# A change to a kernel

A Trainium2 kernel in raw Bass. Each change is traced through the code before it is run; then its result is given, and at the end why.

## The inputs

From the reference program:

~~~python
D_MODEL = 1024
BATCH = 1
SEQ = 256
DEPTH = 2
N_MEM = 256
HEAD_DIM = 64
MIX_WIDTH = D_MODEL
MEM_HEADS = 4
MEM_WIDTH = MEM_HEADS * HEAD_DIM
MAIN_WIDTH = MIX_WIDTH - MEM_WIDTH
SB_HEADS = MAIN_WIDTH // HEAD_DIM
CONV_WIDTH = 3
D_FF = -(-8 * D_MODEL // (3 * 256)) * 256
N_A_LAYERS = DEPTH // 2
N_B_LAYERS = DEPTH - N_A_LAYERS
BLOCK_Q = 128
EPS = 1e-6
CHUNK = 64
N_META = 16
Q_BLOCK = 128
N_MIXERS = 3
NEG_INF = -1e30
REL_BUCKETS = 32
REL_MAX_DIST = 128
REL_HEADS = 16
D_FF_2 = 2816
A_HEADS = 8
A_HD = 64
A_VD = 2 * A_HD
B_HEADS = 16
B_Q_RANK = 256
B_KV_RANK = 256
B_VD = 64
IDX_HEADS = 8
IDX_DIM = 64
TOPK_MAX = 256
C_Q_HEADS = 16
C_KV_HEADS = 2
C_GROUP = C_Q_HEADS // C_KV_HEADS
C_HD = 64
WINDOW = 128
WINDOW_CHUNKS = -(-WINDOW // CHUNK)
C_BEHIND = WINDOW_CHUNKS * CHUNK
_drawn_inputs = setup_inputs
def setup_inputs(seed=0):
    out = dict(first_inputs(seed))
    for name, value in second_inputs(seed + 1).items():
        if name != "x":
            out[name + "_2"] = value
    return out
def setup_inputs(seed=0):
    import zlib
    import numpy as np
    out = dict(_drawn_inputs(seed))
    spreads = {}
    factors = {'kv_norm': 2.742, 'mem_norm': 5.979, 'b_q_norm_2': 8.0}
    for name, (base, spread) in spreads.items():
        noise = np.random.default_rng([zlib.crc32(name.encode()), seed]).standard_normal(out[name].shape)
        drawn = base * np.exp(spread * noise) if base else spread * noise
        out[name] = __import__('jax').numpy.asarray(drawn.astype(out[name].dtype))
    for name, factor in factors.items():
        out[name] = (out[name] * factor).astype(out[name].dtype)
    return out
~~~

## The kernel

This version passes the check below. Parts that the changes do not touch are left out, as marked.

~~~python
from contextlib import ExitStack
import numpy as np
import concourse.bass as bass
from concourse import mybir
F32 = mybir.dt.float32
F32R = mybir.dt.float32r
ACT = mybir.ActivationFunctionType
ALU = mybir.AluOpType
AX = mybir.AxisListType
P = 128
D = 1024
KT = D // P
SEQ = 256
META = 16
TOK = META + SEQ
REAL = slice(META, TOK)
ALL = slice(0, TOK)
F = 2816
FT = F // P
HD = 64
MAIN = 768
MT = MAIN // P
MEM = 256
EPS = 1e-6
HEADS = 16
NEG = -1e30
TAKEN = -3e38
TOPK = 64
SLOT = 3 * KT * P
SPAN = 2 * TOK - 1
KEYS_A = META + P
QA, QB = slice(META, META + P), slice(META + P, TOK)
# ... lines 33 to 38 stand in the diff
           (-2, -2, 2), (-1, -1, 1), (0, 0, 0), (1, 1, 17), (2, 2, 18), (3, 3, 19), (4, 4, 20), (5, 5, 21),
           (6, 6, 22), (7, 7, 23), (8, 11, 24), (12, 15, 25), (16, 22, 26), (23, 31, 27), (32, 45, 28),
           (46, 63, 29), (64, 90, 30), (91, 271, 31)]
G_MIX, G_KV, G_MEM, G_FFN, G_FINAL, G_FFN1, G_LNMIX, G_FFN2 = 0, 16, 24, 32, 48, 56, 72, 88
G_FIRST = G_FFN
G_CONV, G_LATENT, G_BQ = 104, 122, 126
G_REBASE = P
class Stage:
    def __init__(self, name, count, dmas, size):
        self.name, self.count, self.dmas, self.size, self.first = name, count, dmas, size, None
class Chunks:
    def __init__(self, stages):
        self.stages, self.at, self.landed = stages, [], []
        total = [0, 0]
        for st in stages:
            st.first = len(self.at)
            for i in range(st.count):
                g = len(self.at)
                total[g % 2] += 16 * st.dmas if g > 1 else 0
                self.at.append((st, i))
                self.landed.append(total[g % 2])
def plan():
    triple = KT * P * 3
    names = [("mem0", 2, 3, triple), ("conv", MT, 3, triple), ("wo0", 4, 2, 2 * KT * P),
             ("up0", FT, 1, 2 * KT * P), ("down0", KT, 1, F),
             ("mem1", 2, 3, triple), ("stick", MT, 3, triple), ("wo1", 4, 2, 2 * KT * P),
             ("up1", FT, 1, 2 * KT * P), ("down1", KT, 1, F),
             ("up2", FT, 1, 2 * KT * P), ("down2", KT, 1, F),
             ("diff", 8, 3, triple), ("wo2", 4, 2, 2 * KT * P),
             ("up3", FT, 1, 2 * KT * P), ("down3", KT, 1, F),
             ("up4", FT, 1, 2 * KT * P), ("down4", KT, 1, F),
# ... lines 70 to 73 left out
def two_blocks(nc, A, out):
    st, chunks = plan()
    ctx = ExitStack()
    def sb(name, shape, dt=F32, where=ctx):
        return where.enter_context(nc.sbuf_tensor(name, shape, dt))
    def sem(name):
        return ctx.enter_context(nc.semaphore(name))
    with ctx:
# ... lines 82 to 98 left out
        vis = sb("vis", [P, LOGB])
        with ExitStack() as one:
            mg_hi, mg_lo = sb("mg_hi", [P, KT, MEM], F32R, one), sb("mg_lo", [P, KT, MEM], F32R, one)
            kv_hi, kv_lo = sb("kv_hi", [P, KT, SEQ], F32R, one), sb("kv_lo", [P, KT, SEQ], F32R, one)
            rstd_m = sb("rstd_m", [P, MEM], F32, one)
            with ExitStack() as ph:
                act1_both = sb("act1_both", [P, 2, FT, SEQ], F32R, ph)
                pair1 = sb("pair1", [P, 2, 2, SEQ], F32, ph)
                gate1, up1 = pair1[:, 0, :, :], pair1[:, 1, :, :]
            with ExitStack() as ph:
                xin, memin = sb("xin", [P, 2, D], F32, ph), sb("memin", [P, 2, D], F32, ph)
                metain = sb("metain", [META, D], F32, ph)
                vecs, vecs2 = sb("vecs", [P, P], F32, ph), sb("vecs2", [4, P], F32, ph)
            with ExitStack() as ph:
                qkv = sb("qkv", [P, 2, 3, SEQ], F32, ph)
                cu, cy = sb("cu", [P, 2, SEQ + 2], F32, ph), sb("cy", [P, 2, SEQ], F32, ph)
                vn, pm, ptm = sb("vn", [P, 2, P], F32, ph), sb("pm", [P, 4, MEM], F32, ph), sb("ptm", [P, 2, 2 * SEQ], F32, ph)
                nm1, sm1, rs1 = (sb(n, [P, 4], F32, ph) for n in ("nm1", "sm1", "rs1"))
                zm, sl = (sb(n, [P, 2, 384], F32, ph) for n in ("zm", "sl"))
                spl_hi, spl_lo = (sb(n, [P, 2, 384], F32R, ph) for n in ("spl_hi", "spl_lo"))
                tri_r, ones_r = (sb(n, [P, P], F32R, ph) for n in ("tri_r", "ones_r"))
                causal = sb("causal", [P, 384], F32, ph)
                row_sq = sb("row_sq", [P, 2, D], F32, ph)
                row_sums, row_sum = sb("row_sums", [P, 2, 2], F32, ph), sb("row_sum", [P, 2], F32, ph)
                diag = sb("diag", [P, 2, 2, P], F32, ph)
                rbT, brow = sb("rbT", [HEADS, 32], F32, ph), sb("brow", [HEADS, SPAN], F32, ph)
        bias = sb("bias", [P, HEADS, LOG])
        with ExitStack() as ph:
            act2_both = sb("act2_both", [P, 2, FT, TOK], F32R, ph)
            pair2 = sb("pair2", [P, 2, 2, TOK], F32, ph)
# ... lines 129 to 138 stand in the diff
        with ExitStack() as ph:
            kk = sb("kk", [P, 2, TOK], F32, ph)
            kk_hi, kk_lo = sb("kk_hi", [P, 2, TOK], F32R, ph), sb("kk_lo", [P, 2, TOK], F32R, ph)
            cq_hi, cq_lo = sb("cq_hi", [P, 2, SEQ], F32R, ph), sb("cq_lo", [P, 2, SEQ], F32R, ph)
            kid, wi, top = sb("kid", [P, TOK], F32, ph), sb("wi", [P, 2, 8], F32, ph), sb("top", [P, 2, 8], F32, ph)
            rel, score, vb = sb("rel", [P, 2, LOGB], F32, ph), sb("score", [P, LOGB], F32, ph), sb("vb", [P, 3, D], F32, ph)
            lq, rq = sb("lq", [P, 4], F32, ph), sb("rq", [P, 2, 4], F32, ph)
            bpt0, pair_rows = sb("bpt0", [P, SEQ], F32, ph), sb("pair_rows", [2 * META, 2], F32, ph)
            with ExitStack() as sub:
                ck, cks = (sb(n, [P, 2, TOK], F32, sub) for n in ("ck", "cks"))
                qi = sb("qi", [P, 4, SEQ], F32, sub)
                cq, cqs = (sb(n, [P, 2, SEQ], F32, sub) for n in ("cq", "cqs"))
                kd, kds, rck = (sb(n, [P, TOK], F32, sub) for n in ("kd", "kds", "rck"))
                rcq, rkd = sq[:, 0, :], sq[:, 1, :]
                wiT = sb("wiT", [8, SEQ], F32, sub)
                ckn = sb("ckn", [P, 2, TOK], F32, sub)
                ckn_hi, ckn_lo = (sb(n, [P, 2, META + TOK], F32R, sub) for n in ("ckn_hi", "ckn_lo"))
            with ExitStack() as sub:
                qs = sb("qs", [P, 2, 4, SEQ], F32, sub)
                bl = sb("bl", [P, 3, LOGB, 2], F32, sub)
                bnm, bsm, brs = (sb(n, [P, 2, 2, 2], F32, sub) for n in ("bnm", "bsm", "brs"))
                bpt = sb("bpt", [P, 2, 384], F32, sub)
        ot = bias[:, 0:5, :].rearrange("p h c -> p (h c)")[:, 0:2 * D].rearrange("p (t n) -> p t n", n=D)
        gated_sq, gated_ssq = gate1, up1[:, 0, :]
        meta_sq, meta_ssq = up1[:, 1, 0:KT * META], up1[:, 1, KT * META:KT * META + META]
        final_rstd, input_ssq = sq[:, 0, :], sq[:, 1, :]
        bank = ctx.enter_context(nc.psum_tensor("bank", [P, 8, 512], F32))
        scratch = nc.dram_tensor("bias_rows", [HEADS, SPAN], F32, kind="Internal").ap()
        skewed = nc.dram_tensor("bias_copies", [P, HEADS, SPAN], F32, kind="Internal").ap()
        landed = [sem(f"landed{s}") for s in range(2)]
# ... lines 169 to 200 left out
        a_sq, a_sums, a_rms, a_qk, a_vt, a_v = (sem(n) for n in ("a_sq", "a_sums", "a_rms", "a_qk", "a_vt", "a_v"))
        a_logits, a_max, a_exp, a_pd, a_turned, a_pt = (sem(n) for n in ("a_logits", "a_max", "a_exp", "a_pd", "a_turned", "a_pt"))
        a_o, a_osq, a_osum, a_orms, a_oy = (sem(n) for n in ("a_o", "a_osq", "a_osum", "a_orms", "a_oy"))
# ... lines 204 to 212 left out
        padded, a_sq_hi, a_sq_lo = sem("padded"), sem("a_sq_hi"), sem("a_sq_lo")
# ... lines 214 to 307 left out
        def _(sp):
# ... lines 309 to 337 left out
            def pack_squares(c):
                sp.wait_ge(b_sq, rows_squared(c))
                for e, rows in enumerate((slice(0, HD), slice(HD, P))):
                    for piece, source in ((1, rows), (3, slice(HD - rows.start, P - rows.start))):
                        sp.dma_start(qs[rows, c % 2, piece, :], qs[source, c % 2, 2 * e, :]).then_inc(b_rows, 16)
# ... lines 343 to 390 left out
            def load_bias(i):
                for col, q0, rows in ((COL_A, META, P), (COL_B, META + P, P), (COL_M, 0, META)):
                    windows = bass.AP(skewed.tensor, TOK - 1 - q0, [[HEADS * SPAN - 1, rows], [SPAN, HEADS], [1, width(col)]])
                    sp.dma_start(bias[0:rows, bass.ds(2 * i, 2), col], windows[:, bass.ds(2 * i, 2), :]).then_inc(bias_in, 16)
# ... lines 395 to 438 left out
        def _(gp):
            steps = [0]
            def settle(ins):
                steps[0] += 1
                ins.then_inc(g_step, 1)
                gp.wait_ge(g_step, steps[0])
            def split(g, a, b):
                slot, t = g % 2, slice(a, b)
                gp.wait_ge(head_ready, g + 1)
                return gp.tensor_tensor(w_lo[slot][:, t], raw[slot][:, t], w_hi[slot][:, t].bitcast(F32), ALU.subtract)
# ... lines 449 to 498 left out
            def split_uv():
                gp.wait_ge(uv_hi_ready, 1)
                gp.tensor_tensor(uv_lo[:, :, :, :], uv[:, :, :, :], uv_hi[:, :, :, :].bitcast(F32), ALU.subtract).then_inc(uv_ready, 1)
# ... lines 502 to 518 left out
            gp.tensor_tensor(w_lo[1][:, n:2 * n], raw[1][:, n:2 * n], w_hi[1][:, n:2 * n].bitcast(F32),
                             ALU.subtract).then_inc(second_rest[1], 1)
# ... lines 521 to 529 left out
            def feed_forward(f):
                with gp.Fori(0, FT // 2) as i:
                    for s in range(2):
# ... lines 533 to 538 left out
                        gp.tensor_tensor(tile(f.lo, c, f.act_cols), up, tile(f.hi, c, f.act_cols).bitcast(F32),
                                         ALU.subtract).then_inc(act_ready, 1)
# ... lines 541 to 547 left out
            def split_chunks(layer):
                for c in SHARED[layer]:
                    g = st[f"mem{layer}"].first + c
                    gp.wait_ge(rest_ready, g)
                    if layer and c >= 4:
                        t = slice(0, KT * P)
                        gp.wait_ge(stick_head, c - 3)
                        gp.tensor_tensor(w_lo[g % 2][:, t], raw[g % 2][:, t], w_hi[g % 2][:, t].bitcast(F32), ALU.subtract)
                        split(g, KT * P, place(g)[0].size).then_inc(rest_ready, 1)
                    else:
                        split(g, 0, place(g)[0].size).then_inc(rest_ready, 1)
            split_chunks(0)
            sums(2)
            gp.wait_ge(rows_stored, 16)
            feed_forward(ffns[0])
            gp.wait_ge(weights_used, st["mem1"].first)
            gp.tensor_copy(tri_r[:, :], tri[:, :])
            gp.tensor_copy(ones_r[:, :], ones[:, :]).then_inc(stick_consts, 1)
            settle(gp.memset(causal[:, :], 0.0))
            gp.affine_select(out=causal[:, 0:SEQ], in_=causal[:, 0:SEQ], compare_op=ALU.is_gt, fill=NEG, base=0,
                             pattern=[[1, SEQ]], channel_multiplier=-1)
            gp.affine_select(out=causal[:, SEQ:384], in_=causal[:, SEQ:384], compare_op=ALU.is_gt, fill=NEG, base=0,
                             pattern=[[1, P]], channel_multiplier=-1).then_inc(stick_consts, 1)
            split_chunks(1)
            gp.wait_ge(y_ready, 2 * KT)
            gp.memset(bias[:, :, COL_M], 0.0).then_inc(bias_cleared, 1)
            sums(4)
            feed_forward(ffns[1])
            g, n = st["up2"].first + 2, KT * P
            gp.wait_ge(rest_ready, g)
            split(g, n, 3 * n // 2)
            gp.wait_ge(gate_rest, ffns[2].acts + 3)
            split(g, 3 * n // 2, 2 * n).then_inc(rest_ready, 1)
# ... lines 581 to 588 stand in the diff
                split(g, n, 2 * n)
                gp.wait_ge(tile_rest, first_tiles(st["diff"], c))
                split(g, 2 * n, 3 * n).then_inc(rest_ready, 1)
            g = st["wo2"].first + 1
            gp.wait_ge(tile_head, 5)
            gp.tensor_tensor(w_lo[g % 2][:, 0:n], raw[g % 2][:, 0:n], w_hi[g % 2][:, 0:n].bitcast(F32), ALU.subtract).then_inc(wo2_tile, 1)
            sums(8)
            feed_forward(ffns[3])
            for r in range(2):
                gp.dma_start(uv[:, r, :, :], A["b_w_uv_2"][0][:, r * P:(r + 1) * P, :].rearrange("h p n -> p h n")).then_inc(uv_in, 16)
            feed_forward(ffns[4])
            gp.wait_ge(weights_used, st["win"].first + 1)
            gp.memset(bpt0[:, :], 0.0)
            gp.memset(vb[:, 0, :], 0.0).then_inc(padded, 1)
            def add_squares(c):
                gp.wait_ge(drained, st["uq"].first + c + 1)
                gp.tensor_tensor(qs[:, c % 2, 0:4:2, :], qs[:, c % 2, 0:4:2, :], qs[:, c % 2, 1:4:2, :], ALU.add).then_inc(b_sq, 1)
            def add_rows(c):
                gp.wait_ge(b_rows, 64 * (c - PACK_FROM + 1))
                gp.tensor_tensor(qs[:, c % 2, 1, :], qs[:, c % 2, 1, :], qs[:, c % 2, 3, :], ALU.add).then_inc(b_sq, 1)
            gp.wait_ge(i_ckn_hi, 1)
            for e in range(2):
                t = slice(e, 2 * META, 2)
                gp.tensor_tensor(ckn_lo[:, :, t], ckn[:, :, 0:META], ckn_hi[:, :, t].bitcast(F32), ALU.subtract)
            t = slice(2 * META, META + TOK)
            gp.tensor_tensor(ckn_lo[:, :, t], ckn[:, :, REAL], ckn_hi[:, :, t].bitcast(F32), ALU.subtract).then_inc(i_low_keys, 1)
            gp.wait_ge(rest_ready, st["uq"].first + 1)
            split(st["uq"].first + 1, 0, st["uq"].size).then_inc(rest_ready, 1)
            for c in range(2):
                add_squares(c)
# ... lines 619 to 621 left out
            gp.tensor_tensor(kk_lo[:, :, :], kk[:, :, :], kk_hi[:, :, :].bitcast(F32), ALU.subtract).then_inc(i_low_keys, 1)
# ... lines 623 to 640 left out
        def _(act):
            steps = [0]
            def settle(ins):
                steps[0] += 1
                ins.then_inc(a_step, 1)
                act.wait_ge(a_step, steps[0])
# ... lines 647 to 798 left out
            def diff_mixer():
                first = st["diff"].first
                def tiles_head(c, t, signal):
                    g = first + c
                    act.wait_ge(landed[g % 2], chunks.landed[g])
                    act.wait_ge(weights_used, g - 1)
                    act.activation(w_hi[g % 2][:, t], raw[g % 2][:, t], ACT.Copy).then_inc(signal, 1)
                def head_of_output(b):
                    act.wait_ge(a_oy, b + 1)
                    act.activation(y_hi[:, b, :], oy[:, :], ACT.Copy).then_inc(y_hi_ready, 1)
                def output_tile_head(q, signal):
                    g, t = first + 9, slice(q * KT * P, (q + 1) * KT * P)
                    act.wait_ge(landed[g % 2], chunks.landed[g])
                    act.wait_ge(weights_used, g - 1)
                    act.activation(w_hi[g % 2][:, t], raw[g % 2][:, t], ACT.Copy).then_inc(signal, 1)
                def squares(i):
                    act.wait_ge(parts_read, 2 * mixer_order(st["diff"], i) + 2)
                    if i:
                        act.wait_ge(a_sq_lo, i)
                        act.wait_ge(a_sums, i)
                    act.activation(asq[:, :, :], aqkv[:, i % 2, 0:2, :], ACT.Square).then_inc(a_sq, 1)
                for i in range(10):
                    h, b = i - 1, i - 2
                    if 0 <= h < 8:
                        act.wait_ge(a_sums, h + 1)
                        settle(act.activation(qk_norms, qk_norms, ACT.Ln, bias=eps[:, 0:1], scale=1.0 / HD))
                        act.activation(qk_norms, qk_norms, ACT.Exp, scale=-0.5).then_inc(a_rms, 1)
                    if i == 8:
                        output_tile_head(0, tile_head)
                    elif b > 0:
                        head_of_output(b - 1)
                    if 1 <= i < 7:
# ... lines 831 to 838 stand in the diff
                    if 1 <= i < 7:
                        tiles_head(i + 1, slice(KT * P, 3 * KT * P), head_ready)
                    if i == 7:
                        squares(7)
                    if b >= 0:
                        act.wait_ge(a_o, b + 1)
                        act.activation(osq[:, :], bank[:, 5, 0:TOK], ACT.Square).then_inc(a_osq, 1)
                    if 0 <= h < 8:
# ... lines 847 to 854 stand in the diff
                        act.activation(asq_hi[:, :, :], asq[:, :, :], ACT.Copy).then_inc(a_sq_hi, 1)
                    if 0 <= h < 8:
                        act.wait_ge(a_max, h + 1)
                        for t, c in enumerate((COL_A, COL_B, COL_M)):
                            for m in range(2):
                                ins = act.activation(al[:, m, c], al[:, m, c], ACT.Exp, bias=anm[:, t, m:m + 1], accum_out=asm[:, t, m:m + 1])
                        ins.then_inc(a_exp, 1)
                    if b >= 0:
                        act.wait_ge(a_osum, b + 1)
                        settle(act.activation(oln[:, :], bank[:, 3, 0:TOK], ACT.Ln, bias=eps[:, 0:1], scale=1.0 / P))
                        act.activation(oln[:, :], oln[:, :], ACT.Exp, scale=-0.5).then_inc(a_orms, 1)
                    if i == 6:
                        split_ahead(first + 6)
                    if i == 8:
                        tile_ahead(st["wo2"])
                head_of_output(7)
            def values(n):
                act.wait_ge(i_vb, n + 1)
                if n == 0:
                    act.wait_ge(padded, 2)
                    act.wait_ge(rows_paired, 1)
                k, half = width(KEY_TILES[n // 2]), n % 2
                if n < 2:
                    for e in range(2):
                        heads = bank[0:2 * META, VALUE_BANKS[n], :].rearrange("p (h e n) -> p h e n", e=2, n=HD)[:, :, e, :]
                        to = vb[0:2 * META, 0, half * 512:(half + 1) * 512].rearrange("p (h e n) -> p h e n", e=2, n=HD)[:, :, e, :]
                        ins = act.activation(to, heads, ACT.Copy, scale=pair_rows[:, e:e + 1])
                    ins.then_inc(i_vb_out, 1)
                    return
                act.activation(vb[0:k, n // 2, half * 512:(half + 1) * 512], bank[0:k, VALUE_BANKS[n], :], ACT.Copy).then_inc(i_vb_out, 1)
# ... lines 885 to 1120 left out
        def _(v):
            steps = [0]
            def settle(ins):
                steps[0] += 1
                ins.then_inc(v_step, 1)
                v.wait_ge(v_step, steps[0])
            def split(stage, pair, s):
# ... lines 1128 to 1133 left out
                v.tensor_tensor(w_lo[slot][:, 0:n], raw[slot][:, 0:n], w_hi[slot][:, 0:n].bitcast(F32), ALU.subtract).then_inc(rest_ready, 1)
            def split_gate(ups, pair, s):
                slot = (ups.first + s) % 2
                v.wait_ge(gate_head, ups.acts + 2 * pair + s + 1)
                v.tensor_tensor(w_lo[slot][:, GATE], raw[slot][:, GATE], w_hi[slot][:, GATE].bitcast(F32), ALU.subtract).then_inc(gate_rest, 1)
            def split_up(ups, pair, s):
                slot = (ups.first + s) % 2
                v.wait_ge(head_ready, ups.first + 2 * pair + s + 1)
                v.tensor_tensor(w_lo[slot][:, UP], raw[slot][:, UP], w_hi[slot][:, UP].bitcast(F32), ALU.subtract).then_inc(rest_ready, 1)
# ... lines 1143 to 1145 left out
            def prepare(e, d, s, src):
                if prep_targets[e]:
                    v.wait_ge(xg_hi_ready, xg_first[e] + (d // 2 * 2 + 2 if e < 2 else d + 1))
                for t, (hi, lo, gain, cols) in enumerate(prep_targets[e]):
                    ins = v.scalar_tensor_tensor(out=tile(lo, d, cols), in0=src, scalar=column(gains, gain + d),
                                                 in1=tile(hi, d, cols).bitcast(F32), op0=ALU.mult, op1=ALU.subtract)
                    if t == len(prep_targets[e]) - 1:
                        ins.then_inc(xg_ready, 1)
            def tile_ahead(n):
                slot = (outs[n][0].first + 2) % 2
                v.wait_ge(tile_head, (3, 4, 6, 7)[n])
                v.tensor_tensor(w_lo[slot][:, AHEAD], raw[slot][:, 0:KT * P], w_hi[slot][:, AHEAD].bitcast(F32),
                                ALU.subtract).then_inc(tile_rest, 1)
            def first_tile_of(g):
                t = slice(0, KT * P)
                v.wait_ge(diff_head, g - st["diff"].first - 1)
                v.tensor_tensor(w_lo[g % 2][:, t], raw[g % 2][:, t], w_hi[g % 2][:, t].bitcast(F32), ALU.subtract).then_inc(tile_rest, 1)
# ... lines 1163 to 1166 left out
            def split_first_tile(g):
                v.wait_ge(tile_head, g + 1)
                v.tensor_tensor(w_lo[g][:, first_tile], raw[g][:, first_tile], w_hi[g][:, first_tile].bitcast(F32),
                                ALU.subtract).then_inc(tile_rest, 1)
# ... lines 1171 to 1184 left out
            v.tensor_tensor(w_lo[0][:, second_tile_of], raw[0][:, second_tile_of], w_hi[0][:, second_tile_of].bitcast(F32),
                            ALU.subtract).then_inc(second_rest[0], 1)
# ... lines 1187 to 1209 left out
            def lambda_ends():
                v.wait_ge(lam_exp, 1)
                settle(v.tensor_tensor(lam[:, :], edots[:, 0:1], edots[:, 1:2], ALU.subtract))
# ... lines 1213 to 1235 left out
            def stick_chain(u, take):
# ... lines 1237 to 1246 left out
                v.tensor_tensor(spl_lo[:, :, :], soft_tail, spl_hi[:, :, :].bitcast(F32), ALU.subtract).then_inc(s_soft_lo, 1)
                take(1)
                v.wait_ge(s_tails, u + 1)
                v.tensor_tensor(zm[:, :, :], zm[:, :, :], bank[:, 6:8, 0:384], ALU.subtract).then_inc(s_loga, 1)
                take(2)
            def pair_end(y_n, d):
                v.wait_ge(y_hi_ready, y_n + 1)
                v.tensor_tensor(y_lo[:, d, REAL], bank[:, 3, 0:SEQ], y_hi[:, d, REAL].bitcast(F32), ALU.subtract).then_inc(y_ready, 1)
# ... lines 1255 to 1263 left out
            def first_mixers(layer, e):
# ... lines 1265 to 1269 left out
                def take_part(u, p):
                    if u < 2:
                        factor, scale = (rstd_m[:, :], None) if p < 2 else (rstd[:, REAL], HD ** -0.5)
                        take(m, u, p, qkv[:, u % 2, (1, 2, 0)[p], :], bank[:, p, 0:SEQ], factor, scale)
                    elif u < 2 + MT:
                        take(main, u - 2, p, qkv[:, u % 2, p, :], bank[:, p, 0:SEQ], rstd[:, REAL])
                take_part(0, 0)
                take_part(0, 1)
# ... lines 1278 to 1281 left out
                take_part(0, 2)
                if not layer:
                    copy_others()
                for c in range(2 + MT):
                    def next_part(p):
                        take_part(c + 1, p)
# ... lines 1288 to 1293 left out
                        mem_chain(2 * layer + c, next_part, split_next)
                        if not layer:
                            (other_inputs if c == 0 else lambda_ends)()
                        pair_end(y0 + c, 6 + c)
                    elif layer:
                        stick_chain(c - 2, next_part)
                        if c == MT + 1:
                            tile_ahead(1)
                        pair_end(y0 + c, c - 2)
                    else:
                        v.wait_ge(drained, m.first + c + 1)
                        convolve(c - 2)
                        next_part(0)
                        split_next()
                        next_part(1)
                        v.wait_ge(y_hi_ready, y0 + c + 1)
                        v.tensor_tensor(y_lo[:, c - 2, REAL], cy[:, c % 2, :], y_hi[:, c - 2, REAL].bitcast(F32), ALU.subtract).then_inc(y_ready, 1)
                        next_part(2)
                if not layer:
                    tile_ahead(0)
            def diff_mixer():
                stage = st["diff"]
                tiles = tuple(enumerate((COL_A, COL_B, COL_M)))
                v.wait_ge(rstd_ready, 8)
                v.wait_ge(bias_ready, 1)
                def scale_queries_and_keys(h):
                    v.wait_ge(a_rms, h + 1)
                    for m in range(2):
                        ins = v.scalar_tensor_tensor(out=aqkv[:, h % 2, m, :], in0=aqkv[:, h % 2, m, :], scalar=small[:, 1 + m:2 + m],
                                                     in1=qk_norms[:, m, :], op0=ALU.mult, op1=ALU.mult)
                    ins.then_inc(a_qk, 1)
# ... lines 1325 to 1330 stand in the diff
                        if i < 8:
# ... lines 1332 to 1342 stand in the diff
                        elif h == 6:
                            v.wait_ge(rest_ready, stage.first + h + 2)
                            split_ahead(stage.first + h)
                        v.wait_ge(a_logits, h + 1)
                        settle(v.tensor_tensor(al[:, :, :], bank[:, 6:8, 0:LOG], bias[:, h:HEADS:8, :], ALU.add))
                        for t, c in tiles:
                            ins = v.tensor_reduce(anm[:, t, :], al[:, :, c], AX.X, ALU.max, negate=True)
                        ins.then_inc(a_max, 1)
                        if h == 7:
                            rest_of_output(b - 1)
# ... lines 1353 to 1366 stand in the diff
                        for t, c in tiles:
                            ins = v.tensor_scalar(apd[:, c], al[:, 1, c], ars[:, t, 1:2], None, ALU.mult)
                        settle(ins)
                        for t, c in tiles:
                            ins = v.scalar_tensor_tensor(out=apd[:, c], in0=al[:, 0, c], scalar=ars[:, t, 0:1], in1=apd[:, c],
                                                         op0=ALU.mult, op1=ALU.add)
                        ins.then_inc(a_pd, 1)
                    if i == 7:
                        scale_queries_and_keys(7)
                    take_part(2)
                    if i == 9:
                        tile_ahead(2)
                    if b >= 0:
                        v.wait_ge(a_orms, b + 1)
                        v.wait_ge(y_ready, 2 * KT + b)
                        v.scalar_tensor_tensor(out=oy[:, :], in0=bank[:, 5, 0:TOK], scalar=small[:, 0:1], in1=oln[:, :],
                                               op0=ALU.mult, op1=ALU.mult).then_inc(a_oy, 1)
                rest_of_output(7)
            def index():
                win, uqi, uq = st["win"].first, st["uqi"].first, st["uq"].first
                v.wait_ge(rstd_ready, 11)
                v.wait_ge(i_cq_raw, 1)
                v.tensor_tensor(cq[:, :, :], bank[:, 3:5, 0:SEQ], across(rstd[:, REAL], 2), ALU.mult).then_inc(drained, 1)
                v.wait_ge(weights_used, win + 1)
                v.scalar_tensor_tensor(out=wiT[:, :], in0=bank[0:8, 5, REAL], scalar=8 ** -0.5, in1=rstd[0:8, REAL],
                                       op0=ALU.mult, op1=ALU.mult).then_inc(i_w, 1)
                for rows in (0, 32):
                    v.tensor_tensor(kd[rows:rows + 32, :], bank[HD + rows:HD + rows + 32, 5, 0:TOK], rstd[0:32, :], ALU.mult)
                v.tensor_tensor(kd[HD:P, :], bank[HD:P, 5, 0:TOK], rstd[HD:P, :], ALU.mult).then_inc(i_kid, 1)
                split_ahead(win)
# ... lines 1397 to 1402 left out
                v.tensor_tensor(cq_lo[:, :, :], cq[:, :, :], cq_hi[:, :, :].bitcast(F32), ALU.subtract).then_inc(i_cq_ready, 1)
# ... lines 1404 to 1439 left out
            def pick_mixer():
# ... lines 1441 to 1444 left out
                def low_queries(c):
                    hi, lo = late_queries(c)
                    v.wait_ge(drained, first + c + 1)
                    v.tensor_tensor(lo, banks[:, :, P:SEQ], hi.bitcast(F32), ALU.subtract).then_inc(b_q_lo, 1)
# ... lines 1449 to 1469 left out
                for i in range(1, 12):
# ... lines 1471 to 1474 left out
                    if i >= 4:
                        v.wait_ge(y_hi_ready, 3 * KT + i - 3)
                        v.tensor_tensor(y_lo[:, i - 4, REAL], bank[:, 2, HD:HD + SEQ], y_hi[:, i - 4, REAL].bitcast(F32),
                                        ALU.subtract).then_inc(y_ready, 1)
# ... lines 1479 to 1491 left out
            def second_tile(n):
# ... lines 1493 to 1495 left out
                v.tensor_tensor(w_lo[g % 2][:, t], raw[g % 2][:, t], w_hi[g % 2][:, t].bitcast(F32), ALU.subtract).then_inc(rest_ready, 1)
# ... lines 1497 to 1524 left out
            def feed_forward(f, before_last=None):
# ... lines 1526 to 1544 left out
                def split_halves():
                    slot, half = downs.first % 2, F // 2
                    for q, (there, count, signal) in enumerate(((half_head, f.n + 1, half_rest), (head_ready, downs.first + 1, rest_ready))):
                        t = slice(q * half, (q + 1) * half)
                        v.wait_ge(there, count)
                        v.tensor_tensor(w_lo[slot][:, t], raw[slot][:, t], w_hi[slot][:, t].bitcast(F32), ALU.subtract).then_inc(signal, 1)
# ... lines 1551 to 1592 left out
                if e == 5:
                    v.wait_ge(meta_hi, 1)
                    for d in range(KT):
                        v.scalar_tensor_tensor(out=xg_lo[:, d, 0:META], in0=x[:, d, 0:META], scalar=column(gains, G_FFN1 + d),
                                               in1=xg_hi[:, d, 0:META].bitcast(F32), op0=ALU.mult, op1=ALU.subtract)
# ... lines 1598 to 1640 left out
        def _(pe):
# ... lines 1642 to 1678 left out
            def turn(to, src, rows=P):
                return pe.transpose(out=to, in_=src, identity=ident[0:rows, 0:rows])
            pe.wait_ge(ident_ready, 1)
            def fill(n):
                for _ in range(n):
                    turn(bank[:, 6, 0:P], ident[:, :])
            fill(13)
            def turn_inputs(n, src):
                for t in range(2):
                    ins = turn(input_tile(n)[:, t * P:(t + 1) * P], src[:, t, n % KT * P:(n % KT + 1) * P])
                if n % 2:
                    ins.then_inc(turned, 1)
            for half in range(2):
# ... lines 1692 to 1694 left out
                if half == 0:
                    fill(2)
                    pe.wait_ge(vec_first, 48)
                    turn(bank[:, 7, 0:G_FIRST], vecs[0:G_FIRST, :], G_FIRST).then_inc(vecs_turned, 1)
# ... lines 1699 to 1713 left out
            def other_inputs():
                pe.wait_ge(vec_in, 16 * 14)
                pe.wait_ge(x_copied, 2)
                turn(bank[:, 6, 0:P], vecs[:, :])
                turn(bank[:, 6, P:P + 3], vecs2[0:3, :], 3).then_inc(vecs_turned, 1)
                pe.wait_ge(meta_in, 16)
                for d in range(KT):
                    ins = turn(bank[:, 5, d * META:(d + 1) * META], metain[:, d * P:(d + 1) * P], META)
# ... lines 1722 to 1724 left out
            def turn_values(g, q):
                pe.wait_ge(drained, g + 1)
                for t in range(2):
                    ins = turn(bank[:, 6, t * P:(t + 1) * P], qkv[:, q, 2, t * P:(t + 1) * P])
                ins.then_inc(v_turned, 1)
            def mem_steps(u, g, q, mixer, y_n):
# ... lines 1731 to 1737 left out
                def turn_probs():
                    pe.wait_ge(m_probs, u + 1)
                    pe.wait_ge(v_ready, attends("mem", u) + 1)
                    for e in range(2):
                        for t in range(2):
                            for k in range(2):
                                ins = turn(bank[:, 6 + e, k * SEQ + t * P:k * SEQ + (t + 1) * P],
# ... lines 1745 to 1875 left out
                        else:
                            early(layer, p, range(EARLY if p == 2 else EARLY + 1))
                        if u == 0 and layer and p == 0:
                            stats(e)
                        if u == 0 and not layer:
                            (x_turned, lambda: row_stats(1), other_inputs)[p]()
                        if steps[p + 1] and (u, p) != (1, 1):
                            steps[p + 1]()
                    if u < 2:
                        steps = mem_steps(2 * layer + u, g, u % 2, mixer_order(m, u), n)
                    else:
                        steps = stick_steps(u - 2, g, u % 2, mixer_order(main, u - 2), n) if layer and u < 2 + MT else [None] * 4
            def diff_steps(h):
                q = h % 2
                def sums():
                    if h:
                        pe.wait_ge(a_max, h)
                    else:
                        pe.wait_ge(padded, 1)
                    if h == 7:
                        pe.wait_ge(a_sq, 8)
                        for m in range(2):
                            ins = mm(bank[:, 6 + m, 0:TOK], lhsT=halves[:, :], rhs=asq[:, m, :], start=True, stop=True)
                        ins.then_inc(a_sums, 1)
                        return
                    pe.wait_ge(a_sq_lo, h + 1)
                    for m in range(2):
                        mm(bank[:, 6 + m, 0:TOK], lhsT=halves_r[:, :], rhs=asq_hi[:, m, :], start=True, stop=False)
                        ins = mm(bank[:, 6 + m, 0:TOK], lhsT=halves_r[:, :], rhs=asq_lo[:, m, :], start=False, stop=True)
                    ins.then_inc(a_sums, 1)
# ... lines 1906 to 1912 stand in the diff
                def logits():
                    pe.wait_ge(a_qk, h + 1)
                    for col, queries in ((COL_A, QA), (COL_B, QB), (COL_M, slice(0, P))):
                        for m in range(2):
                            ins = mm(bank[:, 6 + m, col], lhsT=aqkv[half(m), q, 0, queries], rhs=aqkv[half(m), q, 1, 0:width(col)],
                                     start=True, stop=True)
# ... lines 1919 to 1940 stand in the diff
                return sums, turn_values, logits, turn_probs, outputs, out_sums
            def diff_mixer():
                stage, steps = st["diff"], [diff_steps(h) for h in range(8)]
                for i in range(8):
                    def part(p, tiles=range(KT)):
                        mixer_part(stage, i, p, xg, ALL, operand(7) if i == 0 and p == 0 else None, tiles)
                        if i == 0 and p == 0:
                            stats(7)
                    sums, turn_values, logits, _, _, _ = steps[i - 1] if i else [None] * 6
                    _, _, _, turn_probs, outputs, out_sums = steps[i - 2] if i > 1 else [None] * 6
                    for step in (lambda: part(0), sums, lambda: part(1), turn_probs,
                                 lambda: part(2, range(4)), logits, turn_values, outputs, lambda: part(2, range(4, KT)), out_sums):
                        if step:
                            step()
                sums, turn_values, logits, turn_probs, outputs, out_sums = steps[7]
                early(2, 0, range(5))
                sums()
                early(2, 1, range(5))
                steps[6][3]()
                logits()
                turn_values()
                steps[6][4]()
                early(2, 2, range(5))
                steps[6][5]()
                for p in range(3):
                    early(2, p, range(5, EARLY))
                early(2, 3, range(4))
                turn_probs()
                early(2, 3, range(4, EARLY))
                outputs()
# ... lines 1971 to 1976 left out
            def index():
# ... lines 1978 to 1994 left out
                for t in range(2):
                    ins = turn(bank[:, 7, t * 8:(t + 1) * 8], wiT[:, t * P:(t + 1) * P], 8)
# ... lines 1997 to 2060 left out
            def pick_steps(c):
# ... lines 2062 to 2101 left out
                def turn_probs():
# ... lines 2103 to 2107 left out
                    for e in range(2):
                        for i, a in enumerate((META, KEYS_A + META, KEYS_A + META + P)):
                            turn(bank[:, 5 + e, i * P:(i + 1) * P], bl[:, c % 3, a:a + P, e])
                    for i, a in enumerate((0, KEYS_A)):
                        ins = turn(bank[0:2 * META, 7, i * P:(i + 1) * P], bl[:, c % 3, a:a + META, :].rearrange("p m e -> p (m e)"))
# ... lines 2113 to 2344 left out
            def output(n):
                for i, d in enumerate(range(KT - LAST, KT) if n else range(KT - LAST)):
                    pe.wait_ge(drained, ffns[5].downs.first + d + 1)
                    for t in range(2):
                        ins = turn(turned_output(n, t)[:, i * P:(i + 1) * P], x[:, d, META + t * P:META + (t + 1) * P])
# ... lines 2350 to 2365 left out
~~~

## The check

Each version is built for the chip and then run in the instruction-level simulator with its race detector on. The run must end, and the outputs must be finite and agree with the reference within bounds. A version can fail by a data race, a semaphore race, a deadlock, NaN or inf, wrong values, a read of memory that it has not written, or a refusal by the build. The simulator fills memory that was never written with NaN and refuses most reads of bytes that still belong to an earlier tile.

## Change 1, to the kernel above

~~~diff
--- before.py
+++ after.py
@@ -33,6 +33,7 @@
 COL_A, COL_B, COL_M = slice(0, KEYS_A), slice(KEYS_A, KEYS_A + TOK), slice(KEYS_A + TOK, KEYS_A + TOK + META)
 LOG = KEYS_A + TOK + META
 LOGB = KEYS_A + TOK
+STACK = [slice(32 * r, 32 * r + META) for r in range(3)]
 KEY_TILES = (slice(0, META), QA, QB)
 BUCKETS = [(-271, -91, 15), (-90, -64, 14), (-63, -46, 13), (-45, -32, 12), (-31, -23, 11), (-22, -16, 10),
            (-15, -12, 9), (-11, -8, 8), (-7, -7, 7), (-6, -6, 6), (-5, -5, 5), (-4, -4, 4), (-3, -3, 3),
@@ -129,10 +130,10 @@
             gate2, up2 = pair2[:, 0, :, :], pair2[:, 1, :, :]
         with ExitStack() as ph:
             aqkv = sb("aqkv", [P, 2, 3, TOK], F32, ph)
-            asq, avn = sb("asq", [P, 2, TOK], F32, ph), sb("avn", [P, 3, P], F32, ph)
+            asq, avn = sb("asq", [P, 2, TOK], F32, ph), sb("avn", [P, 2, P], F32, ph)
             al, apd = sb("al", [P, 2, LOG], F32, ph), sb("apd", [P, LOG], F32, ph)
             anm, asm, ars = (sb(n, [P, 3, 2], F32, ph) for n in ("anm", "asm", "ars"))
-            apt, apt0 = sb("apt", [P, 384], F32, ph), sb("apt0", [P, TOK], F32, ph)
+            apt, apt0, avn0 = sb("apt", [P, 384], F32, ph), sb("apt0", [P, TOK], F32R, ph), sb("avn0", [P, P], F32R, ph)
             osq, oln, oy = (sb(n, [P, TOK], F32, ph) for n in ("osq", "oln", "oy"))
             asq_hi, asq_lo = (sb(n, [P, 2, TOK], F32R, ph) for n in ("asq_hi", "asq_lo"))
             halves_r = sb("halves_r", [P, P], F32R, ph)
@@ -581,8 +582,9 @@
             feed_forward(ffns[2])
             gp.wait_ge(weights_used, st["diff"].first)
             gp.tensor_copy(halves_r[:, :], halves[:, :])
-            gp.memset(apt0[:, :], 0.0)
-            gp.memset(avn[:, 0, :], 0.0).then_inc(padded, 1)
+            settle(gp.memset(apt[:, 0:TOK], 0.0))
+            gp.tensor_copy(apt0[:, :], apt[:, 0:TOK])
+            gp.tensor_copy(avn0[:, :], apt[:, 0:P]).then_inc(padded, 1)
             for c in range(2, 8):
                 g, n = st["diff"].first + c, KT * P
                 gp.wait_ge(rest_ready, g)
@@ -831,8 +833,10 @@
                         tiles_head(i + 1, slice(0, KT * P), diff_head)
                     if b >= 0:
                         act.wait_ge(a_turned, b + 1)
-                        act.activation(apt[:, :], bank[:, 3, 0:384], ACT.Copy)
-                        act.activation(apt0[0:META, :], bank[0:META, 4, 0:TOK], ACT.Copy).then_inc(a_pt, 1)
+                        act.activation(apt0[STACK[0], :], bank[0:META, 4, 0:TOK], ACT.Copy).then_inc(a_pt, 1)
+                        act.activation(apt[:, :], bank[:, 3, 0:384], ACT.Copy).then_inc(a_pt, 1)
+                        act.wait_ge(a_pt, 4 * b + 1)
+                        act.activation(apt0[STACK[2], :], apt0[STACK[0], :].bitcast(F32), ACT.Copy).then_inc(a_pt, 1)
                     if i == 8:
                         head_of_output(b - 1)
                         output_tile_head(1, head_ready)
@@ -847,8 +851,9 @@
                         act.wait_ge(a_vt, h + 1)
                         if not h:
                             act.wait_ge(padded, 1)
-                        act.activation(avn[0:META, 0, :], bank[0:META, 4, 0:P], ACT.Copy)
-                        act.activation(avn[:, 1:3, :], bank[:, 4, P:3 * P].rearrange("p (a b) -> p a b", b=P), ACT.Copy).then_inc(a_v, 1)
+                        for rows in STACK[0:2]:
+                            act.activation(avn0[rows, :], bank[0:META, 4, 0:P], ACT.Copy)
+                        act.activation(avn[:, :, :], bank[:, 4, P:3 * P].rearrange("p (a b) -> p a b", b=P), ACT.Copy).then_inc(a_v, 1)
                     if i < 7:
                         squares(i)
                         act.wait_ge(a_sq, i + 1)
@@ -1325,6 +1330,12 @@
                 def rest_of_output(b):
                     v.wait_ge(y_hi_ready, 2 * KT + b + 1)
                     v.tensor_tensor(y_lo[:, b, :], oy[:, :], y_hi[:, b, :].bitcast(F32), ALU.subtract).then_inc(y_ready, 1)
+                def low_probs(b):
+                    v.wait_ge(a_pt, 4 * b + 1)
+                    v.tensor_tensor(apt0[STACK[1], :], bank[0:META, 4, 0:TOK], apt0[STACK[0], :].bitcast(F32), ALU.subtract).then_inc(a_pt, 1)
+                def low_values(h):
+                    v.wait_ge(a_v, 2 * h + 1)
+                    v.tensor_tensor(avn0[STACK[2], :], bank[0:META, 4, 0:P], avn0[STACK[0], :].bitcast(F32), ALU.subtract).then_inc(a_v, 1)
                 for i in range(10):
                     h, b = i - 1, i - 2
                     def take_part(p):
@@ -1332,11 +1343,10 @@
                             take(stage, i, p, aqkv[:, i % 2, p, :], bank[:, p, 0:TOK], rstd[:, :])
                     if 0 <= h < 7:
                         scale_queries_and_keys(h)
-                    if b > 0 and i != 8:
-                        rest_of_output(b - 1)
                     take_part(0)
-                    if i == 7:
-                        take_part(1)
+                    take_part(1)
+                    if b >= 0:
+                        low_probs(b)
                     if 0 <= h < 8:
                         if h < 6:
                             first_tile_of(stage.first + h + 2)
@@ -1353,14 +1363,15 @@
                             g, t = st["wo2"].first + 1, slice(KT * P, 2 * KT * P)
                             v.wait_ge(head_ready, g + 1)
                             v.tensor_tensor(w_lo[g % 2][:, t], raw[g % 2][:, t], w_hi[g % 2][:, t].bitcast(F32), ALU.subtract).then_inc(rest_ready, 1)
-                    if i != 7:
-                        take_part(1)
+                    if b > 0 and i != 8:
+                        rest_of_output(b - 1)
                     if i < 7:
                         if i:
                             v.wait_ge(a_sums, i)
                         v.wait_ge(a_sq_hi, i + 1)
                         v.tensor_tensor(asq_lo[:, :, :], asq[:, :, :], asq_hi[:, :, :].bitcast(F32), ALU.subtract).then_inc(a_sq_lo, 1)
                     if 0 <= h < 8:
+                        low_values(h)
                         v.wait_ge(a_exp, h + 1)
                         settle(v.reciprocal(ars[:, :, :], asm[:, :, :]))
                         settle(v.tensor_scalar(ars[:, :, 1], ars[:, :, 1], lam[:, 0:1], None, ALU.mult))
@@ -1906,7 +1917,7 @@
                 def turn_values():
                     pe.wait_ge(drained, st["diff"].first + h + 1)
                     if h:
-                        pe.wait_ge(a_pt, h)
+                        pe.wait_ge(a_pt, 4 * h)
                     for t, keys in enumerate(KEY_TILES):
                         ins = turn(bank[0:width(keys), 4, t * P:(t + 1) * P], aqkv[:, q, 2, keys])
                     ins.then_inc(a_vt, 1)
@@ -1919,22 +1930,22 @@
                     ins.then_inc(a_logits, 1)
                 def turn_probs():
                     pe.wait_ge(a_pd, h + 1)
-                    pe.wait_ge(a_v, h + 1)
+                    pe.wait_ge(a_v, 2 * (h + 1))
                     if h:
                         pe.wait_ge(a_orms, h)
                     for i, c in enumerate((META, KEYS_A + META, KEYS_A + META + P)):
                         turn(bank[:, 3, i * P:(i + 1) * P], apd[:, c:c + P])
-                    turn(bank[0:META, 4, 0:META], apd[0:META, COL_M], META)
+                    turn(bank[0:META, 4, 0:P], apd[:, COL_M])
                     for i, c in enumerate((0, KEYS_A)):
                         ins = turn(bank[0:META, 4, META + i * P:META + (i + 1) * P], apd[:, c:c + META])
                     ins.then_inc(a_turned, 1)
                 def outputs():
-                    pe.wait_ge(a_pt, h + 1)
+                    pe.wait_ge(a_pt, 4 * (h + 1))
                     if h:
                         pe.wait_ge(a_oy, h)
-                    mm(bank[:, 5, 0:TOK], lhsT=avn[:, 0, :], rhs=apt0[:, :], start=True, stop=False)
-                    mm(bank[:, 5, META:TOK], lhsT=avn[:, 1, :], rhs=apt[:, 0:SEQ], start=False, stop=False)
-                    mm(bank[:, 5, META + P:TOK], lhsT=avn[:, 2, :], rhs=apt[:, SEQ:384], start=False, stop=True).then_inc(a_o, 1)
+                    mm(bank[:, 5, 0:TOK], lhsT=avn0[:, :], rhs=apt0[:, :], start=True, stop=False)
+                    mm(bank[:, 5, META:TOK], lhsT=avn[:, 0, :], rhs=apt[:, 0:SEQ], start=False, stop=False)
+                    mm(bank[:, 5, META + P:TOK], lhsT=avn[:, 1, :], rhs=apt[:, SEQ:384], start=False, stop=True).then_inc(a_o, 1)
                 def out_sums():
                     pe.wait_ge(a_osq, h + 1)
                     mm(bank[:, 3, 0:TOK], lhsT=ones[:, :], rhs=osq[:, :], start=True, stop=True).then_inc(a_osum, 1)
~~~

### Trace

1. The hunks in order.
- `STACK`: partitions 0:16, 32:48, 64:80.
- SBUF: `avn` becomes [P,2,P]; `apt0` becomes F32R; `avn0` [P,P] F32R is new.
- GpSimd: zeroes `apt[:, 0:TOK]`, copies it into `apt0` and `avn0`, increments `padded`.
- ScalarE probabilities: three copies, each incrementing `a_pt`; bank 4 to `apt0[STACK[0]]`, bank 3 to `apt`, `STACK[0]` to `STACK[2]`.
- ScalarE values: bank 4 to `avn0[STACK[0]]` and `avn0[STACK[1]]`, then `avn`, `a_v`.
- VectorE: `low_probs`, `low_values` read bank 4, increment `a_pt`, `a_v`; `take_part(1)` moves up, `rest_of_output` moves down.
- TensorE: waits become `4 * h`, `2 * (h + 1)`, `4 * (h + 1)`; the meta transpose becomes 128 columns wide; `outputs` uses `avn0`, `avn[:, 0:2]`.

2. Space and arithmetic. `avn` loses 512 B per partition and `avn0` adds 512 B, so the total is unchanged. The stacked matmul contracts probabilities hi, lo, hi (partitions 0, 32, 64) with values hi, hi, lo: hi·hi + lo·hi + hi·lo. All other partitions are zero on both sides: `apt[:, 0:TOK]` is 272 columns, settled before both copies, and ScalarE waits `padded` 1 at h = 0 before its first `avn0` write, which precedes its `apt` and `apt0` writes. The product is the intended one.

3. Operands. `low_probs` and `low_values` each take one PSUM input and one SBUF input at partition 0 and write SBUF at partition 32 or 64. The Trainium skill, PSUM — Partial Sum Buffer, allows VectorE one tensor input from PSUM, and the rule on two SBUF inputs in different quadrants needs two. In bank 5 the float32r matmul with `start=True` writes 128 partitions × 272 columns, which covers the columns the two fp32 matmuls then add to.

4. `a_pt` counted by hand. Each b gives three ScalarE increments and one VectorE increment.
- b = 0: the value goes 0 to 4; ScalarE and VectorE wait 1, TensorE waits 4.
- b = 3: 12 to 16; waits 13, 13, 16. b = 7: 28 to 32; waits 29, 29, 32.
Can 4b+1 be met by another increment? The VectorE increment and the third ScalarE one both stand behind a wait for 4b+1. The bank-3 copy follows the bank-4 copy on ScalarE, whose queue that PSUM page calls strict FIFO; the page does not state completion order for two ScalarE instructions, so this stays a possible fault. Increments of b+1 need `a_turned` b+2, which TensorE gives after `outputs(b)` has waited 4(b+1). The rounds do not mix.

5. `a_v`. ScalarE gives 2h+1 on the `avn` copy, VectorE waits 2h+1 and gives 2h+2, `turn_probs` waits 2(h+1). For h = 0: 1, 2; for h = 7: 15, 16. The next round needs `a_vt` h+2, and TensorE runs `turn_probs(h)` before `turn_values(h+1)`. One increment meets each wait. `low_values` reads `avn0[STACK[0]]`, written by the ScalarE copy two places before the one that carries the increment; the passing code had one such earlier copy, and visibility rests on the same unstated completion order as in step 4. Possible, not certain.

6. Bank 4 between engines. The PSUM page forbids two engines in one bank × quadrant, reads included. In `low_probs` VectorE reads bank 4 after 4b+1, when ScalarE has left it for bank 3 and SBUF. In `low_values` all three ScalarE reads of bank 4 precede or carry the `a_v` increment. TensorE rewrites bank 4 in `turn_values(h)` after `a_pt` 4h, which includes `low_probs(h-1)`, and in `turn_probs(h)` after `a_v` 2(h+1), which includes `low_values(h)`. Both waits close it.

7. Overwrites of `avn0` and `apt0`. ScalarE trip i waits `a_o` b+1 = h before the value copies of h, so `outputs(h-1)` has read `avn0`. `apt0` for b is written in trip b+2, after trip b+1 waited `a_o` b. VectorE's writes follow ScalarE's through `a_pt` and `a_v`. Ordered.

8. Deadlock from the new VectorE order? In trip i VectorE needs `a_pt` 4b+1, hence `turn_probs(b)`, which needs `a_pd` b+1 and `a_v` 2(b+1), both given in VectorE trip i-1. TensorE's `logits(h)` needs `a_qk` h+1, given at the top of trip i (for h = 7 at the end of trip 7). `rest_of_output(b-1)` still precedes the `y_ready` wait at the end of the trip, and `head_of_output(b-1)` needs `a_oy` b from trip i-1. `low_values(h)` needs `turn_values(h)`, which needs `low_probs(h-1)`, earlier in the same trip. No cycle appears in the printed lines; `take` and `mixer_part` are left out.

9. The widened transpose. The old line read `apd[0:META, COL_M]`; the new one is `turn(bank[0:META, 4, 0:P], apd[:, COL_M])` and reads 128 partitions, columns 416:432. Output columns 16:128 are overwritten by the next turn, which writes `META:META + P` = 16:144; matmuls complete in program order on TensorE. Who writes partitions 16:128 of `apd[:, COL_M]`? VectorE writes `apd[:, c]` on all partitions. Its sources: `logits` uses queries `slice(0, P)` for COL_M, so banks 6 and 7 are written on 128 partitions; `gp.memset(bias[:, :, COL_M], 0.0)` fills the bias rows that `load_bias` does not. Every row has its maximum subtracted, so `asm` is at least 1 and `ars` is finite. No unwritten byte and no NaN enters. The read is behind `a_pd` h+1 as before.

10. Two TensorE writes in bank 4. The old meta turn contracted 16 rows, the new one 128 like its neighbours, so all three use the full array and no two row tiles share the bank.

11. The new GpSimd write of `apt`. `apt` lies in a phase whose bytes are shared with the tensors of the other phases. The memset stands after `gp.wait_ge(weights_used, st["diff"].first)`, which follows the down matmuls of `ffns[2]`, and after GpSimd's own `feed_forward(ffns[2])`. The phase is laid out as before up to `avn`, and `al` through `apt0` sit 512 B lower; `avn0` follows `apt0`, so `osq` onward keep their addresses. Offsets from the phase start: aqkv 6528, asq 2176, avn 1024, al 3456, apd 1728, three of 24, so `apt` starts near 14984 B, inside `act2_both` (47872 B), whose last readers are those down matmuls. The `weights_used` wait closes it.

12. Neighbours of the third ScalarE copy. It reads `apt0[STACK[0]]` after `act.wait_ge(a_pt, 4 * b + 1)`, so the same-engine read after write has its semaphore. It reads those rows together with VectorE, both in SBUF and read-only, and the two write different partitions, 64:80 and 32:48.

13. Weighing. No fault is certain on every schedule. Possible ones, in order: the wait `a_pt` 4b+1 with increments from two engines near it, which a checker could call ambiguous once the bank-3 copy and `low_probs` are both in flight, though no wait falls on 4b+2 or 4b+3; then a build refusal over the float32r or partition-shifted operands. The riskiest new access is VectorE's read of bank 4 and `apt0[STACK[0]]` in `low_probs`, closed by `v.wait_ge(a_pt, 4 * b + 1)` before it and `pe.wait_ge(a_pt, 4 * h)` after it. The forecast is a pass.

Verdict before the run: it passes the check (chance of passing: 62 in 100).

### Result

The version passed the check. It also gave the right result on a Trainium2 chip.

## Why change 1 passed

A near version failed with a data race:

~~~text
PsumBankConflict: PSUM bank conflict (core 0): DVE READ(bank) and the earlier Activation READ(bank) both use PSUM bank 4, partitions 0-31, and nothing orders them: the earlier instruction is Activation instruction #612 and engine DVE is only synchronized with Activation instructions through #611.
Prior Instruction I-2772 : ACT Activation out=[dt.float32r@apt0_set+17408:[[272, 16], [1, 272]]] in=[dt.float32@bank_set+2048:[[4096, 16], [1, 272]], 0, 1, 0] func=ActivationFunctionType.Copy 
[cut]
~~~

From that version to this one:

~~~diff
--- before.py
+++ after.py
@@ -835,6 +835,7 @@
                         act.wait_ge(a_turned, b + 1)
                         act.activation(apt0[STACK[0], :], bank[0:META, 4, 0:TOK], ACT.Copy).then_inc(a_pt, 1)
-                        act.activation(apt0[STACK[2], :], bank[0:META, 4, 0:TOK], ACT.Copy)
                         act.activation(apt[:, :], bank[:, 3, 0:384], ACT.Copy).then_inc(a_pt, 1)
+                        act.wait_ge(a_pt, 4 * b + 1)
+                        act.activation(apt0[STACK[2], :], apt0[STACK[0], :].bitcast(F32), ACT.Copy).then_inc(a_pt, 1)
                     if i == 8:
                         head_of_output(b - 1)
@@ -1331,5 +1332,5 @@
                     v.tensor_tensor(y_lo[:, b, :], oy[:, :], y_hi[:, b, :].bitcast(F32), ALU.subtract).then_inc(y_ready, 1)
                 def low_probs(b):
-                    v.wait_ge(a_pt, 3 * b + 1)
+                    v.wait_ge(a_pt, 4 * b + 1)
                     v.tensor_tensor(apt0[STACK[1], :], bank[0:META, 4, 0:TOK], apt0[STACK[0], :].bitcast(F32), ALU.subtract).then_inc(a_pt, 1)
                 def low_values(h):
@@ -1917,5 +1918,5 @@
                     pe.wait_ge(drained, st["diff"].first + h + 1)
                     if h:
-                        pe.wait_ge(a_pt, 3 * h)
+                        pe.wait_ge(a_pt, 4 * h)
                     for t, keys in enumerate(KEY_TILES):
                         ins = turn(bank[0:width(keys), 4, t * P:(t + 1) * P], aqkv[:, q, 2, keys])
@@ -1940,5 +1941,5 @@
                     ins.then_inc(a_turned, 1)
                 def outputs():
-                    pe.wait_ge(a_pt, 3 * (h + 1))
+                    pe.wait_ge(a_pt, 4 * (h + 1))
                     if h:
                         pe.wait_ge(a_oy, h)
~~~

The change adds a second PSUM reader, VectorE, to bank 4, and that is where it could most easily break. The Trainium skill, PSUM — Partial Sum Buffer, states the rule: two engines in one bank × quadrant at once collide, reads against reads included, and readers can get wrong data.

In the near version ScalarE filled `apt0[STACK[2], :]` by a second read of `bank[0:META, 4, 0:TOK]`, issued after the copy that carries the increment `low_probs` waits for. `v.wait_ge(a_pt, 3 * b + 1)` covered the first read only. The message says this: DVE is synchronized with Activation through #611, and the bank-4 read is #612. Its output offset fits: 17408 = 64 × 272, partition 64, which is `STACK[2]`. The message cuts the VectorE instruction; it is likely the subtract in `low_probs`.

This version copies `STACK[2]` from SBUF, `apt0[STACK[0], :].bitcast(F32)`. In the probability block ScalarE reads bank 4 once, with the instruction that increments `a_pt` to 4b+1, so `v.wait_ge(a_pt, 4 * b + 1)` orders VectorE behind it. The new same-engine read after write has `act.wait_ge(a_pt, 4 * b + 1)`. With four increments per head, `pe.wait_ge(a_pt, 4 * h)` keeps `turn_values` out of bank 4 until `low_probs` has finished.

The trace in hindsight. Step 6 decided it: ScalarE has left bank 4 when `a_pt` reaches 4b+1. Step 11 says "`apt` starts near 14984 B" with "three of 24"; `avn0` is declared after `apt`, and 6528 + 2176 + 1024 + 3456 + 1728 + 72 = 14984 holds, so the step stands. The result settles step 13's doubts for the check: no semaphore race on `a_pt`, no build refusal. The chip run was right. Steps 8 and 11 rested on left-out lines: `take`, `mixer_part`, the increments of `weights_used`.

To carry over. When a change adds a second engine that reads a PSUM bank, list every access of the first engine to that bank × quadrant and check that the awaited increment covers the last of them, even when both engines only read.
